# A change to a kernel

A Trainium2 kernel in raw Bass. Each change is traced through the code before it is run; then its result is given, and at the end why.

## The inputs

From the reference program:

~~~python
D_MODEL = 1024
BATCH = 1
SEQ = 512
DEPTH = 1
HEAD_DIM = 128
N_HEADS = D_MODEL // HEAD_DIM
GDN_HEADS = N_HEADS // 2
NSA_HEADS = N_HEADS - GDN_HEADS
GDN_WIDTH = GDN_HEADS * HEAD_DIM
NSA_WIDTH = NSA_HEADS * HEAD_DIM
GDN_CONV = 4
GDN_CHUNK = 64
CMP_BLOCK = 32
CMP_STRIDE = 16
SEL_BLOCK = 64
N_SELECT = 16
WINDOW = 512
Q_BLOCK = 128
D_FF = 2816
FFN_CONV = 3
N_GATES = 3
IN_SPLITS = (GDN_WIDTH, GDN_WIDTH, GDN_WIDTH, GDN_WIDTH, GDN_HEADS, GDN_HEADS,
             NSA_WIDTH, HEAD_DIM, HEAD_DIM, HEAD_DIM, HEAD_DIM, HEAD_DIM, HEAD_DIM,
             N_GATES * NSA_HEADS)
N_IN = 4 * GDN_WIDTH + 2 * GDN_HEADS + NSA_WIDTH + 6 * HEAD_DIM + N_GATES * NSA_HEADS
EPS = 1e-6
NEG_INF = -1e30
FORCE_BONUS = 1e4
CHUNK = 64
N_META = 16
META_PAD = (CHUNK - N_META % CHUNK) % CHUNK
RMS_EPS = 1e-6
GLA_HEADS = 4
GLA_DK = D_MODEL // 8
GLA_DV = D_MODEL // 4
GLA_GATE_RANK = 16
GLA_GATE_NORM = 16.0
GLA_QK = GLA_HEADS * GLA_DK
GLA_VW = GLA_HEADS * GLA_DV
def setup_inputs(seed=0):
    out = dict(first_inputs(seed))
    for name, value in second_inputs(seed + 1).items():
        if name != "x":
            out[name + "_2"] = value
    return out
def setup_inputs(seed=0):
    import zlib
    import numpy as np
    out = dict(_drawn_inputs(seed))
    spreads = {}
    factors = {'norm1_w': 4.274,
     'gdn_out_norm_w': 5.154,
     'nsa_q_norm_w': 8.0,
     'nsa_k_norm_cmp': 29.367,
     'nsa_k_norm_slc': 8.0,
     'nsa_k_norm_win': 8.0,
     'cmp_k_pos': 8.0,
     'cmp_v_pos': 61.259,
     'norm2_w': 3.692,
     'ffn_conv_b': 3.82,
     'gla_b_gate_2': 2.83,
     'gla_norm_w_2': 98.561,
     'ssd_d_2': 200.0,
     'ssd_norm_w_2': 182.304,
     'ln_final_w_2': 22.825,
     'ln_mix_w_2': 3.583,
     'ssd_conv_b_2': 32.753,
     'ln_ffn_w_2': 64.0}
    for name, (base, spread) in spreads.items():
        noise = np.random.default_rng([zlib.crc32(name.encode()), seed]).standard_normal(out[name].shape)
        drawn = base * np.exp(spread * noise) if base else spread * noise
        out[name] = __import__('jax').numpy.asarray(drawn.astype(out[name].dtype))
    for name, factor in factors.items():
        out[name] = (out[name] * factor).astype(out[name].dtype)
    return out
~~~

## The kernel

This version passes the check below. Parts that the changes do not touch are left out, as marked.

~~~python
import concourse.bass as bass
from concourse import mybir
from contextlib import ExitStack
F32 = mybir.dt.float32
R32 = mybir.dt.float32r
U32 = mybir.dt.uint32
ALU = mybir.AluOpType
ACT = mybir.ActivationFunctionType
AX = mybir.AxisListType
M, A_, S_ = ALU.mult, ALU.add, ALU.subtract
NEG = -1e30
EPS = 1e-6
class Mark:
    def __init__(self, name, sem, base):
        self.name, self.sem, self.base = name, sem, base
# ... lines 16 to 18 left out
    def wait_ge(self, mark, v):
        v += mark.base
        if v > self.met.get(mark.sem.name, 0):
            self.e.wait_ge(mark.sem, v)
            self.met[mark.sem.name] = v
    def then_inc(self, ins, mark):
        ins.then_inc(mark.sem, 1)
        self.sent[mark.name] = self.sent.get(mark.name, 0) + 1
        self.end = (mark, self.sent[mark.name])
    def settle(self):
        self.wait_ge(*self.end)
# ... lines 30 to 36 stand in the diff
    [("u_mm", 15), ("at_t", 48), ("go_mm", 4), ("gat_mm", 4), ("tM_mm", 4)],
    [("u_all", 15), ("g1_mm", 26), ("wS_mm", 3), ("ga_mm", 16), ("tB_mm", 4)],
    [("me_mm", 1), ("cmp2", 2), ("dc_mm", 2), ("g2_mm", 26), ("go_all", 4), ("gS_mm", 16), ("tBm_mm", 4)],
    [("at_pv", 16), ("go_mm2", 8), ("ss_mm", 32)],
    [("g3_mm", 26), ("gsq_mm", 4), ("cb_mm", 4)],
    [("gall", 4), ("sg_mm", 16)],
    [("scv", 1), ("st_sq", 40)],
    [("hi", 32), ("sco", 16), ("ge_u", 128)],
# ... lines 45 to 56 left out
    [("ada_sum", 22), ("go_rc", 4), ("r1", 8), ("fc", 44), ("qk_v", 8), ("glo", 2), ("G", 5), ("vm", 4), ("gk_m",
     4), ("om", 8), ("up", 8), ("raw0", 2), ("dt_v", 2), ("ctm", 8), ("gm", 8), ("r2", 8), ("pq", 16), ("seld", 8),
# ... lines 59 to 75 left out
class Sems:
    def __init__(self, nc, ctx):
        self.made = {}
        for row in CHAINS:
            sem, base = ctx.enter_context(nc.semaphore(row[0][0])), 0
# ... lines 81 to 99 left out
def together(*gens):
    for _ in weave(*gens):
# ... lines 102 to 121 left out
def flat(ap):
    return ap.rearrange("p a b -> p (a b)")
# ... lines 124 to 128 left out
def const_array():
# ... lines 130 to 154 left out
    return np.concatenate([a.astype(np.float32) for _, a in parts], axis=1)
# ... lines 156 to 162 left out
def build(nc, D, shapes):
    with ExitStack() as ctx:
        _build(nc, D, ctx)
def _plan():
    plan = []
    def want(name, lo, hi, n, parts=True):
        for i in range(lo, hi):
            plan.append((name, i, n, parts))
# ... lines 171 to 202 left out
    for g in range(4):
        want("xs2", 2 * g, 2 * g + 2, 2048)
        want("bc2", g, g + 1, 2048)
        want("z2", 2 * g, 2 * g + 2, 2048)
    want("gateb", 0, 4, 2048)
# ... lines 208 to 214 stand in the diff
def _build(nc, D, ctx):
    s = Sems(nc, ctx)
    def sb(name, shape, dt=F32, c=ctx):
        return c.enter_context(nc.sbuf_tensor(name, shape, dt))
    cst = sb("cst", [128, D["consts"].shape[1]])
    C = {k: cst[:, o:o + n] for k, (o, n) in CONST.items()}
    cols = sb("cols", [128, D["cols"].shape[1]])
    cc = {k: cols[:, o:o + n] for k, (o, n) in COLS.items()}
# ... lines 223 to 238 left out
    bank = [ctx.enter_context(nc.psum_tensor(f"bank{i}", [128, 512], F32)) for i in range(8)]
# ... lines 240 to 246 left out
    sd_ = nc.dram_tensor("score_spill", (4, 128, 2048), F32).ap()
    gd_ = nc.dram_tensor("gelu_spill", (64, 128, 2, ND), F32).ap()
    wd_ = nc.dram_tensor("weight_spill", (7, 64, 128, 2, 64), F32).ap()
    def norm_bufs(i, c):
        return ([sb(f"nt{j}_{i}", [128, 512], F32, c) for j in range(2)],
                [sb(f"nq{j}_{i}", [128, 512], F32, c) for j in range(3)],
# ... lines 253 to 302 left out
    with ExitStack() as ar:
        oT = sb("oT", [128, 8, 512], F32, ar)
        qk = sb("qk", [128, 8, 512], F32, ar)
        with ExitStack() as am:
# ... lines 307 to 311 left out
            msk = sb("msk", [128, 1024], U32, am)
# ... lines 313 to 326 left out
    lt, ltm = flat(oT[:, 0:4, :]), oT[:, 4, 0:64]
    g2w = oT[0:16, 5, :]
    glo = flat(oT[:, 6:8, :])[0:16, 0:528]
    ya = qk
    with ExitStack() as ar:
# ... lines 332 to 364 left out
        ysl = [sb(f"ysl{j}", [128, 2, 512], R32, ar) for j in range(3)]
        ya2 = sb("ya2", [128, 8, 512], F32, ar)
        mt = [sb(f"mt{j}", [128, 512], F32, ar) for j in range(3)]
        nb[3] = norm_bufs(3, ar)
        sb("up_to_raw", [128, 1532], F32, ar)
# ... lines 370 to 377 stand in the diff
        sr = sb("sr", [128, 256], F32, ar)
        top = sb("top", [128, 16, 16], F32, ar)
        tix = sb("tix", [128, 16, 16], U32, ar)
        best = sb("best", [128, 8, 16], F32, ar)
        pix = sb("pix", [128, 8, 16], U32, ar)
        pa = sb("pa", [128, 8, 16], U32, ar)
        paf = sb("paf", [128, 2, 128], F32, ar)
# ... lines 385 to 390 stand in the diff
        gst = [sb(f"gst{j}", [128, ND], F32, ar) for j in range(2)]
    cand = eq = s_[:, :, :].rearrange("p (h x) k -> p h (x k)", h=8)
    with ExitStack() as ar:
        gv = [sb(f"gv{j}", [128, 2, ND], F32, ar) for j in range(3)]
# ... lines 395 to 409 left out
    SLOT = {(n, i): k for k, (n, i, _, _) in enumerate(plan)}
# ... lines 411 to 416 left out
    def load(y, k):
# ... lines 418 to 423 left out
        y.e.dma_start(ring[k % 4][:, 0:n], D[name][i][:, 0:n]).then_inc(s(f"ring{k % 4}").sem, 16)
    def loads(y, name, lo, hi):
        for i in range(lo, hi):
            load(y, SLOT[name, i] + 4)
    def high(a, q):
# ... lines 429 to 433 left out
        a.then_inc(a.e.activation(wh[q % 2][:, 0:n], ring[k % 4][:, 0:n], ACT.Copy), s("whi"))
# ... lines 435 to 440 left out
    def next_high(a, name, i):
        if PART[SLOT[name, i]] + 2 < len(PART):
            high(a, PART[SLOT[name, i]] + 2)
# ... lines 444 to 446 left out
    def take(p, name, i):
        k = SLOT[name, i]
        if k in PART:
            p.wait_ge(s("parts"), PART[k] + 1)
            return wh[PART[k] % 2], wl[PART[k] % 2]
        p.wait_ge(s(f"ring{k % 4}"), 16 * (k // 4 + 1))
        return ring[k % 4]
    def gone(name, i, sem, v):
        k = SLOT[name, i]
        if k in PART:
            used[PART[k]] = (sem, v)
        else:
            freed[k] = (sem, v)
    def end_sc(a):
        a.then_inc(a.e.activation(dots[:, 0:1], C["ones"][:, 0:1], ACT.Copy), s("sc_end"))
    def end_ve(v):
        v.then_inc(v.e.memset(dots[:, 1:2], 0.0), s("ve_end"))
    def arrive(line, k):
        line.wait_ge(s("sc_end"), k)
        line.wait_ge(s("ve_end"), k)
    def mm(p, out, pairs, start=True, stop=True, check=True):
        for i, (l, r) in enumerate(pairs):
            ins = p.e.matmul(out, l, r, start=start and i == 0, stop=stop and i == len(pairs) - 1,
                             skip_group_check=not check)
        return ins
    def mm3(p, out, pairs, start=True, stop=True, check=True):
# ... lines 473 to 475 left out
        return mm(p, out, each, start, stop, check)
# ... lines 477 to 479 left out
    hk = lambda k: (hh[:, k, 16:528], hl[:, k, 16:528])
# ... lines 481 to 490 left out
    def dense(p, name, n0, n1, per, kt, rhs, ready, place, free, sem, v0, s0=0):
        for i in range(n0 // per, n1 // per):
            w = tiles(take(p, name, s0 + i), per, kt)
            if i == 0 and ready is not None:
                for a in range(per):
                    if free(a) is not None:
                        p.wait_ge(*free(a))
                for k in range(kt):
                    p.wait_ge(*ready(k))
                    for a in range(per):
                        ins = mm3(p, place(a), [(w(a, k), rhs(k))], k == 0, k == kt - 1)
                        if k == kt - 1:
                            p.then_inc(ins, sem)
                yield from range(per)
            else:
                for a in range(per):
                    n = i * per + a
                    if free(n) is not None:
                        p.wait_ge(*free(n))
                    p.then_inc(mm3(p, place(n), [(w(a, k), rhs(k)) for k in range(kt)]), sem)
                    yield n
            gone(name, s0 + i, sem, v0 + i * per + per)
    def run(g):
        for _ in g:
            pass
# ... lines 516 to 542 left out
    def norm_square(a, i, src, k, ready):
# ... lines 544 to 546 left out
        a.then_inc(a.e.activation(square_place(i, k)[:, :], src[:, k, :], ACT.Square), s("st_sq"))
# ... lines 548 to 568 left out
    def norm_roots(a, i, src):
        nt, nq, nr = nb[i]
        for k in range(8):
            if k >= 2:
                a.wait_ge(s("st_mm"), 8 * i + k - 1)
            a.then_inc(a.e.activation(nt[k % 2][:, :], src[:, k, :], ACT.Square), s("st_sq"))
# ... lines 575 to 592 left out
    def norm_ve(v, i, src, wcol, shift=None, out=None):
# ... lines 594 to 603 left out
        for k in range(8):
            if out is not None:
                v.then_inc(stt(v.e, out[:, k, :], src[:, k, :], wcol[:, k:k + 1], bank[6][:, :], M, M), s("fin"))
# ... lines 607 to 609 left out
            v.then_inc(stt(v.e, nq[k % 3][:, :], src[:, k, :], wcol[:, k:k + 1], bank[6][:, :], M, M), s("nq"))
# ... lines 611 to 614 left out
    h_ready = lambda i: lambda k: (s("h"), 8 * i + k + 1)
# ... lines 616 to 656 left out
    def first_sc(a):
        a.e.dma_start(cols[:, :], D["cols"]).then_inc(s("cols").sem, 16)
        a.e.dma_start(cst[:, :], D["consts"]).then_inc(s("consts").sem, 16)
        a.e.dma_start(mT[:, :, :], D["metaT"]).then_inc(s("meta").sem, 16)
        a.wait_ge(s("cols"), 16)
# ... lines 662 to 669 left out
    def first_ve(v):
        v.wait_ge(s("cols"), 16)
# ... lines 672 to 721 left out
    def units_square(a, x):
        for j in range(*UNITS[x]):
            src = unit[j][0]
            if j >= 4:
                a.wait_ge(s("u_mm"), j - 3)
            a.then_inc(a.e.activation(rs[j % 4][:, 0:src.shape[1]], src, ACT.Square), s("u_sq"))
# ... lines 728 to 731 left out
    def units_root(a, x):
        r, c, _ = units_at(x)
# ... lines 734 to 743 left out
    def units_scale(v, x):
        for j in range(*UNITS[x]):
            src, _, fac = unit[j]
            v.wait_ge(s("u_all"), j + 1)
            v.then_inc(stt(v.e, src, src, fac, bank[4 + j % 3][:, 0:src.shape[1]], M, M), s("u_fin"))
    cmp_in = lambda w: w[:, :].rearrange("p (a n) -> p a n", a=16)
    def compress_pe(p, c, half):
# ... lines 751 to 754 left out
        p.then_inc(mm(p, bank[3][:, 0:31], [(w[:, a, :], blk[:, 16 * half + a, :]) for a in range(16)],
                      half == 0, half == 1), s("cmp_h"))
        gone("cmpw1", 2 * c + half, s("cmp_h"), 2 * c + half + 1)
    def compressed_pe(p):
# ... lines 759 to 761 left out
        p.then_inc(mm(p, bank[3][:, 0:31], [(w2[:, 0:128], hidk[:, 0:31])], check=False), s("cmp2"))
        p.then_inc(mm(p, bank[3][0:31, 128:256], [(hid[:, 0:31], w2[:, 128:256])], check=False), s("cmp2"))
# ... lines 764 to 767 left out
    def blocks_ve(v, c):
        src = kvc[:, c, 0:512].rearrange("p (n s) -> p s n", s=16)
# ... lines 770 to 773 left out
        v.then_inc(v.e.tensor_tensor(blk[:, 0:16, :], src[:, :, 0:31], bc(pos[:, 0:16], 31), A_), s("ve"))
        v.then_inc(v.e.tensor_tensor(blk[:, 16:32, :], src[:, :, 1:32], bc(pos[:, 16:32], 31), A_), s("blk"))
# ... lines 776 to 779 left out
    def decay_pe(p):
# ... lines 781 to 783 left out
        p.then_inc(mm(p, bank[3][:, 0:16], [(C["upper"], g16)], check=False), s("dc_mm"))
        p.then_inc(mm(p, bank[3][:, 16:32], [(C["ones"], g16)], check=False), s("dc_mm"))
# ... lines 786 to 803 left out
    def decay_ve(v):
# ... lines 805 to 816 left out
        v.then_inc(v.e.tensor_copy(flat(sm["gc"][:, :, :]), bank[3][:, 0:16]), s("ve"))
        v.then_inc(v.e.tensor_copy(flat(sm["gt"][:, :, :]), bank[3][:, 16:32]), s("ve"))
# ... lines 819 to 833 left out
    def meta_high(a):
        a.wait_ge(s("me_v"), 2)
        a.then_inc(a.e.activation(hh[:, :, 0:16], q16[:, :, :], ACT.Copy), s("me_a"))
# ... lines 837 to 1014 left out
    READ = "AAADDDA"
# ... lines 1016 to 1043 left out
        for _ in range(j):
# ... lines 1045 to 1074 left out
    def lane_sc(a, j):
# ... lines 1076 to 1081 left out
        for _ in range(j):
            yield
        for i, what in enumerate(LANE):
# ... lines 1085 to 1100 left out
            elif what == "X0":
                a.then_inc(a.e.activation(t["X"], ps, ACT.Copy), sc)
            elif what == "w":
                a.then_inc(a.e.activation(t["wT"][:, :, :], ps, ACT.Copy), sc)
            else:
                a.then_inc(a.e.activation(t["u"][:, :, :], ps, ACT.Copy), sc)
# ... lines 1107 to 1111 left out
        for _ in range(j):
# ... lines 1113 to 1143 left out
    def chain_pe(p):
        lanes_read(p)
        for at in CHAIN:
# ... lines 1147 to 1166 left out
            elif what == "norm":
# ... lines 1168 to 1170 left out
                p.then_inc(column_sums(p, bank[3], flat(t["XT"][:, :, :]), True), s("go_mm"))
# ... lines 1172 to 1174 left out
    def chain_sc(a):
        for n in range(len(CHAIN)):
            yield
            for mt in range(4):
                t, at = chunk(mt), CHAIN_AT["norm", mt]
                if n == CHAIN_AT["out", mt]:
                    a.wait_ge(s("co_mm"), mt + 1)
                    a.then_inc(a.e.activation(t["out"], quad(bank[2][:, :]), ACT.Copy), s("c_o"))
# ... lines 1183 to 1187 left out
                if n == CHAIN_AT["all", mt] + 1:
                    a.wait_ge(s("go_m"), mt + 1)
                    a.then_inc(a.e.activation(hh[:, 0:4, 16 + 128 * mt:144 + 128 * mt], t["out"], ACT.Copy), s("go_hi"))
# ... lines 1191 to 1243 left out
    def attn_pe(p):
        for n in range(51):
# ... lines 1246 to 1270 left out
            if n >= 5 and n % 3 == 2:
# ... lines 1272 to 1282 left out
                p.then_inc(mm(p, pm[:, 128:256], pairs, check=False), s("at_pv"))
# ... lines 1284 to 1288 left out
    def attn_sc(a):
        for n in range(51):
# ... lines 1291 to 1308 left out
            if n >= 5 and n % 3 == 2:
# ... lines 1310 to 1312 left out
                a.then_inc(a.e.activation(hh[:, 4 + h, 16 + 128 * mt:144 + 128 * mt], pm[:, 128:256], ACT.Copy), s("at_hi"))
# ... lines 1314 to 1324 left out
                v.then_inc(v.e.tensor_reduce(s4[:, 0:1], ps[:, 0:span_of(n)], AX.X, ALU.max), s("ve"))
# ... lines 1326 to 1394 left out
    def ffn_sc(a):
# ... lines 1396 to 1408 left out
        for half in range(2):
            for n in range(22):
# ... lines 1411 to 1414 left out
                else:
# ... lines 1416 to 1418 left out
                    a.then_inc(a.e.activation(ffh[:, n // 2, :], fcv[t % 6][:, :], ACT.Copy), s("fhi"))
# ... lines 1420 to 1477 left out
    def gla_in_pe(p):
        p.wait_ge(s("me_h"), 1)
        for i in range(4):
            w = tiles(take(p, "qk2", i), 2, 8)
            for y in range(2):
                n = 2 * i + y
                if n == 0:
                    for k in range(8):
                        p.wait_ge(*h_ready(2)(k))
# ... lines 1487 to 1490 left out
                elif 2 <= n < 4:
                    p.then_inc(mm3(p, bank[n][:, :], [(w(y, k), hk(k)) for k in range(8)]), s("qk_mm"))
# ... lines 1493 to 1504 left out
        def decays():
            p.wait_ge(s("g2w"), 16)
            for h in range(4):
                p.wait_ge(*((s("glo"), 2) if h < 2 else (s("G"), h - 1)))
                p.then_inc(mm(p, bank[4 + h % 2][:, :], [(g2w[:, 128 * h:128 * h + 128], glo[:, 16:528])]), s("G_mm"))
            for h in range(4):
                ins = mm(p, bank[7][:, 256 + 16 * h:272 + 16 * h], [(g2w[:, 128 * h:128 * h + 128], glo[:, 0:16])],
                         check=False)
# ... lines 1513 to 1531 left out
    def gla_in_sc(a):
        arrive(a, 4)
        for n in range(4):
            a.wait_ge(s("qk_mm"), n + 1)
            a.then_inc(a.e.activation(qk[:, n, :], bank[n % 4][:, :], ACT.Copy, scale=128 ** -0.5), s("qk_a"))
# ... lines 1537 to 1542 left out
        for i in range(4):
            for j in range(4):
                a.wait_ge(s("vt_mm"), 4 * i + j + 1)
                a.then_inc(a.e.activation(vt[:, j, 256 * i:256 * i + 256], bank[j][:, 0:256], ACT.Copy), s("vt"))
# ... lines 1547 to 1555 left out
    def gla_in_ve(v):
# ... lines 1557 to 1563 left out
                v.then_inc(v.e.tensor_copy(km[:, n - 4, :], ps[:, 0:16]), s("ve"))
# ... lines 1565 to 1569 left out
        for x in range(2):
            v.wait_ge(s("glo_mm"), x + 1)
            v.wait_ge(s("xsp"), 16)
# ... lines 1573 to 1593 left out
    def logs_sc(a):
        a.wait_ge(s("xsp"), 16)
# ... lines 1596 to 1650 left out
        v.then_inc(v.e.tensor_copy(glg[h % 2][:, :].unsqueeze(2), by8(eG)[:, :, 63:64]), s("ve"))
# ... lines 1652 to 1663 left out
    def gscan_pe(p):
# ... lines 1665 to 1683 left out
        for h in range(5):
# ... lines 1685 to 1695 left out
            if here:
# ... lines 1697 to 1703 left out
                p.then_inc(mm(p, bank[1][:, 0:256], [(kdmt[:, :], vm[:, 256 * h:256 * h + 256])]), s("gS0_mm"))
# ... lines 1705 to 1745 left out
    def gscan_sc(a):
        def copied(b, dv):
            a.wait_ge(s("go_mm2"), 2 * b + dv + 1)
            a.then_inc(a.e.activation(oT[:, 2 * b + dv, :], bank[4 + dv][:, :], ACT.Copy), s("go_c"))
# ... lines 1750 to 1778 left out
        for k in range(8):
            a.wait_ge(s("om"), k + 1)
            a.then_inc(a.e.activation(oh[:, k, :], oT[:, k, :], ACT.Copy), s("oh"))
# ... lines 1782 to 1857 left out
    def gates_pe(p):
        for t in range(16):
# ... lines 1860 to 1868 left out
            p.then_inc(mm3(p, bank[6 + x][:, :], [(w(x, k), hk(k)) for k in range(4, 8)], start=False), s("ga_mm"))
# ... lines 1870 to 1935 left out
    def project_pe(p, T):
# ... lines 1937 to 1944 left out
        if T == 6:
            p.wait_ge(s("up"), 8)
            p.wait_ge(s("dt_av"), 1)
            p.then_inc(mm(p, bank[3][:, 0:160], [(C["cum64"], flat(av[:, :, :]))], check=False), s("dt_c"))
            p.then_inc(mm(p, bank[3][:, 160:320], [(C["same64"], flat(av[:, :, :]))], start=False, check=False), s("dt_c"))
            p.then_inc(mm(p, bank[5][:, 0:256], [(C["ones"], al2)]), s("dt_e"))
# ... lines 1951 to 2011 left out
    def project_sc(a, T):
        g, i = (T - 1) // 20, (T - 1) % 20
        if 0 <= T - 1 < 80:
            ps = bank[(T - 1) % 2]
            if i < 12:
# ... lines 2017 to 2022 left out
                a.then_inc(a.e.activation(raw[n % 2][:, 3 + 264 * x:267 + 264 * x], ps[:, 0:264], ACT.Copy), s("pj_x"))
# ... lines 2024 to 2049 left out
    def decays_sc(a, T):
# ... lines 2051 to 2065 left out
        if T == 9:
            a.wait_ge(s("dt_e"), 1)
            a.then_inc(a.e.activation(flat(eal[:, :, :]), bank[5][:, 0:256], ACT.Exp), s("dt_x"))
    def project_turn_sc(a, g, i):
        xsg, Bt, ps = sets[g % 2]["xsg"], sets[g % 2]["Bt"], bank[2]
        if i in (6, 8, 10, 12):
# ... lines 2072 to 2075 left out
            a.then_inc(a.e.activation(xsg[:, :, 128 * n:128 * n + 128], quad(ps[:, :]), ACT.Copy), s("pj_t"))
        elif i == 14:
# ... lines 2078 to 2082 left out
            a.then_inc(a.e.activation(xsm, ps[0:16, :], ACT.Copy), s("pj_tM"))
        elif i == 16:
            a.wait_ge(s("tB_mm"), g + 1)
            a.then_inc(a.e.activation(Bt[:, :, :], quad(ps[:, :]), ACT.Copy), s("pj_tB"))
        elif i == 18:
# ... lines 2088 to 2090 left out
            a.then_inc(a.e.activation(Bm[:, :], ps[0:16, 0:128], ACT.Copy), s("pj_tBm"))
# ... lines 2092 to 2121 left out
    def decays_ve(v, T):
# ... lines 2123 to 2143 left out
        if T == 7:
            v.wait_ge(s("dt_c"), 2)
            v.then_inc(v.e.tensor_copy(flat(ac[:, :, :]), bank[3][:, 0:160]), s("ve"))
            v.settle()
            v.then_inc(ts(v.e, nac[:, :, :], ac[:, 0:4, :], -1.0, M), s("ve"))
            v.then_inc(tt(dtx, bank[3][:, 160:320], flat(ac[:, :, :]), S_), s("dt_v"))
# ... lines 2150 to 2156 left out
            v.then_inc(v.e.tensor_copy(te[:, 8, :], x[:, 4, :]), s("ve"))
# ... lines 2158 to 2220 left out
    def scan_sc(a, t, o):
# ... lines 2222 to 2239 left out
        elif j == 3 and fin_at(g, o):
            for n in fin_at(g, o):
# ... lines 2242 to 2246 left out
                a.then_inc(a.e.activation(fin_place(g, n)[:, 0, :], fin_bank(g, n)[:, :], ACT.Copy,
# ... lines 2248 to 2332 left out
    def ssd_sc(a):
        for T in range(TICKS):
# ... lines 2335 to 2337 left out
            if T - 1 in LAST:
                next_high(a, *LAST[T - 1])
        end_sc(a)
# ... lines 2341 to 2361 left out
    def out2_pe(p):
        for k in range(12):
            h_, l_ = take(p, "upssd", k // 2)
# ... lines 2365 to 2373 left out
            gone("upssd", k // 2, s("usk"), k + 1)
        for n in range(8):
            w = tiles(take(p, "upssd", 6 + n // 4), 4, 4)
            p.then_inc(mm3(p, ob[n][:, :], [(w(n % 4, k), ys_part(p, 12 + k)) for k in range(4)], start=False), s("us"))
            gone("upssd", 6 + n // 4, s("us"), n + 1)
        w = tiles(take(p, "wout2", 0), 2, 8)
        for k0, k1 in ((0, 7), (7, 8)):
            for n in range(2):
                for k in range(k0, k1):
                    p.wait_ge(s("ml"), k + 1)
                    ins = mm3(p, ob[n][:, :], [(w(n, k), hk(k))], k == 0, k == 7)
                if k1 == 8:
                    p.then_inc(ins, s("w2"))
        gone("wout2", 0, s("w2"), 2)
        run(dense(p, "wout2", 2, 8, 2, 8, hk, None, lambda n: ob[n][:, :], lambda n: None, s("w2"), 0))
        norm_pe(p, 3)
    def out2_sc(a):
        for i in range(6):
            next_high(a, "upssd", i)
        for n in range(8):
            a.wait_ge(s("gm"), n + 1)
            a.then_inc(a.e.activation(hh[:, n, 16:528], mt[n % 3][:, :], ACT.Copy), s("mh"))
            if n in (4, 7):
                next_high(a, "upssd", 6 if n == 4 else 7)
        arrive(a, 7)
        r2 = lambda k: (s("r2"), k + 1)
        for i in range(3):
            next_high(a, "wout2", i)
# ... lines 2402 to 2406 left out
        next_high(a, "wout2", 3)
        norm_root(a, 3)
        norm_high(a, 3)
        end_sc(a)
    def out2_ve(v):
# ... lines 2412 to 2417 left out
        arrive(v, 7)
        v.wait_ge(s("ya2"), 16)
        for n in range(8):
# ... lines 2421 to 2424 left out
            v.then_inc(tt(m, m, ya2[:, n, :], A_), s("gm"))
# ... lines 2426 to 2435 left out
            norm_add(v, 3, n - 1)
            if n in (1, 3, 5):
                next_low(v, "wout2", n // 2)
        norm_mean(v, 3)
# ... lines 2440 to 2472 stand in the diff
            v.wait_ge(s("wq_mm"), n + 1)
# ... lines 2474 to 2509 stand in the diff
                          rep(top[:, 2 * h + 1, :], 16), A_), s("ve"))
        v.settle()
# ... lines 2512 to 2518 stand in the diff
            v.then_inc(ts(v.e, pa[:, :, :], pix[:, :, :], by, op), s("ve"))
            v.settle()
            v.then_inc(v.e.tensor_copy(paf[:, x, :], flat(pa[:, :, :])), s("ve"))
        yield
        for c in range(2):
# ... lines 2524 to 2530 left out
            for h in range(8):
                e3 = eq[:, h, :].rearrange("p (k a) -> p k a", k=16)
                v.then_inc(tt(e3, e3, rep(top[:, 2 * h + c, :], 16), M), s("ve"))
# ... lines 2534 to 2541 left out
        v.then_inc(tt(w3, best[:, :, :], best[:, :, 0:1].to_broadcast([128, 8, 16]), S_), s("wdf"))
        v.wait_ge(s("wex"), j + 1)
        v.then_inc(v.e.tensor_reduce(red8[:, 0, :], w3, AX.X, A_), s("ve"))
# ... lines 2545 to 2547 left out
        v.then_inc(tt(w3, w3, bc(red8[:, 1, :], 16), M), s("wsel"))
        if j == 0:
            v.then_inc(stt(v.e, gsel[0:GT, 0, :], sel[0:GT, 0, :], 128.0, sel[0:GT, 1, :], M, A_), s("gsel"))
            v.wait_ge(s("wsel"), 1)
# ... lines 2552 to 2565 stand in the diff
    def hot_pe(p, j):
        yield
        yield
        p.wait_ge(s("wsel"), j + 1)
        if j:
            p.wait_ge(s("ijw"), j)
        for c in range(3):
            ins = tr(p, bank[4][:, 128 * c:128 * c + 128], sel[:, c, :])
        p.then_inc(ins, s("ijw_mm"))
        yield
        yield
        yield
        for t, q in quads(j):
            if t >= 3:
                p.wait_ge(s("stg"), t - 2)
            p.wait_ge(s("ab"), t + 1)
            for z in range(4):
                ins = mm(p, bank[5 + t % 3][:, 128 * z:128 * z + 128], [(Ah[t % 3][:, z, :], Bh[t % 3][:, z, :])],
                         start=z == 0, check=False)
            p.then_inc(ins, s("ab_mm"))
            yield
        yield
# ... lines 2588 to 2593 stand in the diff
                a.wait_ge(s(f"wst{b % 2}"), 64 * (b // 2))
            a.wait_ge(s("ab_mm"), t + 1)
            a.then_inc(a.e.activation(place[:, :, 4 * (q % 16):4 * (q % 16) + 4].rearrange("p j t -> p t j"),
                                      quad(bank[5 + t % 3][:, :]), ACT.Copy), s("stg"))
            yield
        yield
    def hot_ve(v, j):
        for _ in range(3):
# ... lines 2602 to 2605 left out
        v.then_inc(v.e.tensor_copy(flat(ijw[:, :, :]), bank[4][:, 0:384]), s("ijw"))
# ... lines 2607 to 2617 left out
        for _ in range(3):
            yield
    def hot_sy(y, j):
        for _ in range(5):
# ... lines 2622 to 2631 left out
        yield
    def choose(top, hot, start):
        yield from top(0)
        for j in range(3):
            yield from weave((hot(j), 1), (top(j + 1), 0.75))
# ... lines 2637 to 2643 stand in the diff
        yield from choose(lambda j: top_ve(v, j), lambda j: hot_ve(v, j), start_ve(v))
    def choose_sy(y):
        yield from choose(lambda j: top_sy(y, j), lambda j: hot_sy(y, j), start_sy(y))
    def u_pe(p):
        for t in range(128):
            if t % 2 == 0:
                w = tiles(take(p, "u", t // 2), 2, 8)
# ... lines 2651 to 2654 left out
            p.then_inc(mm3(p, bank[t % 4][:, 0:ND], [(w(t % 2, k), hkd(k)) for k in range(4, 8)], start=False), s("u_t"))
            if t % 2:
                gone("u", t // 2, s("u_t"), t + 1)
            yield
    def u_sc(a):
        for t in range(128):
            yield
            if t % 2:
                next_high(a, "u", t // 2)
            a.wait_ge(s("u_t"), t + 1)
# ... lines 2665 to 2675 left out
    def u_sy(y):
        for t in range(128):
            if t % 2 == 0:
                loads(y, "u", t // 2, t // 2 + 1)
            yield
# ... lines 2681 to 2693 stand in the diff
        together((u_ve(v), 1), (choose_ve(v), CHOOSE))
    vbank = [bank[(4 + d) % 8] for d in range(8)]
    def fetch(y, i):
        if i < 3:
            y.wait_ge(s("ab_mm"), 112)
# ... lines 2699 to 2714 left out
    def upper(a, i):
        a.wait_ge(s("gw"), i + 1)
        if i >= 2:
            a.wait_ge(s("v_mm"), i - 1)
        a.then_inc(a.e.activation(ph[i % 2][:, :, :], gv[i % 3][:, :, :], ACT.Copy), s("ph"))
# ... lines 2720 to 2730 left out
    def turned_sc(a, x):
        a.wait_ge(s("hT_mm"), x + 1)
        a.then_inc(a.e.activation(hT[:, 512 * x:512 * x + 512], bank[4][:, :], ACT.Copy), s("hT"))
    def gather_po(g):
# ... lines 2735 to 2738 left out
        for n in range(128):
            if n >= 4:
                g.wait_ge(s("gd"), n - 3)
            g.e.indirect_dma_start(ub[n % 4][:, :], None, D["urow" if n < 64 else "vrow"],
# ... lines 2743 to 2771 left out
    def start_idle():
        for _ in range(6):
            yield
    def start_sy(y):
        for i in range(3):
            fetch(y, i)
        yield from start_idle()
    def start_pe(p):
        p.wait_ge(s("ijw"), 4)
        turned_pe(p, 0)
        yield
        yield
        yield
        p.wait_ge(s("hT"), 1)
        turned_pe(p, 1)
        yield
        yield
        yield
# ... lines 2790 to 2801 left out
    def start_ve(v):
        for _ in range(5):
# ... lines 2804 to 2808 left out
    def v_pe(p):
        p.wait_ge(s("stg"), 112)
        p.wait_ge(s("hT"), 2)
        for i in range(64):
            h_, l_ = take(p, "v", i)
            p.wait_ge(s("pl"), i + 1)
            for d in range(8):
# ... lines 2816 to 2821 left out
                if i == 62:
                    p.wait_ge(s("gd"), 128)
                    for x in range(2):
                        ins = mm(p, vbank[d][:, 0:GT], [(acc[:, 128 * d:128 * d + 128], ident[:, GT * x:GT * x + GT])],
                                 start=False, check=False)
                if i == 63:
                    p.then_inc(ins, s("vd"))
            if i < 63:
                p.then_inc(ins, s("v_mm"))
            gone("v", i, s("v_mm") if i < 63 else s("vd"), i + 1 if i < 63 else 8)
# ... lines 2832 to 2844 left out
    def v_ve(v):
# ... lines 2846 to 2854 left out
        for d in range(8):
            v.wait_ge(s("vd"), d + 1)
# ... lines 2857 to 2860 left out
    def v_sy(y):
        y.e.dma_start(x3[:, :, :], xd_).then_inc(s("x3").sem, 16)
        for i in range(64):
            if i < 60:
                loads(y, "v", i, i + 1)
            if i + 3 < 64:
                fetch(y, i + 3)
        for d in range(8):
            y.wait_ge(s("fin"), d + 1)
            y.e.dma_start(D["out"][:, d, :], fin[:, d, :]).then_inc(s("out").sem, 16)
# ... lines 2871 to 2883 left out
    def scalar(e):
# ... lines 2885 to 2892 left out
        score_sc(a)
# ... lines 2894 to 2907 left out
    def sync(e):
        y = Line(e)
        y.e.dma_start(x0[:, :, :], D["xT"]).then_inc(s("x0").sem, 16)
        for k in range(4):
            load(y, k)
        loads(y, "ada", 0, 8)
        for name, lo, hi in (("win1", 0, 2), ("cmpw1", 0, 1), ("win1", 2, 3), ("cmpw1", 1, 2), ("win1", 3, 5),
# ... lines 2915 to 2917 left out
            loads(y, name, lo, hi)
# ... lines 2919 to 2923 left out
        loads(y, "ada", 12, 24)
        loads(y, "wout1", 0, 2)
        arrive(y, 3)
        y.e.dma_start(x1[:, :, :], D["xT"]).then_inc(s("x1").sem, 16)
        loads(y, "wout1", 2, 4)
        for half in range(2):
            loads(y, "wup", 11 * half, 11 * half + 11)
            loads(y, "wdn", 8 * half, 8 * half + 8)
        loads(y, "qk2", 0, 2)
        y.wait_ge(s("rd"), 16)
        y.e.dma_start(xd_, x1[:, :, :]).then_inc(s("xsp").sem, 16)
        arrive(y, 4)
        y.e.dma_start(msk[:, :], D["masks"]).then_inc(s("msk").sem, 16)
        y.wait_ge(s("xsp"), 16)
        y.e.dma_start(g2w, D["gate2w"]).then_inc(s("g2w").sem, 16)
        loads(y, "qk2", 2, 4)
        loads(y, "glow", 0, 1)
        loads(y, "v2", 0, 4)
        for t in range(16):
            if t % 2 == 0:
                loads(y, ("gout2", "gatea")[t // 8], t % 8 // 2, t % 8 // 2 + 1)
# ... lines 2945 to 2955 left out
        loads(y, "upgla", 0, 4)
# ... lines 2957 to 2959 left out
        loads(y, "dt2", 0, 1)
        def group(g):
            loads(y, "xs2", 2 * g, 2 * g + 2)
            loads(y, "bc2", g, g + 1)
            loads(y, "z2", 2 * g, 2 * g + 2)
        for g in range(4):
            group(g)
        loads(y, "gateb", 0, 2)
# ... lines 2968 to 2975 left out
        loads(y, "gateb", 2, 4)
        arrive(y, 7)
# ... lines 2978 to 2981 left out
        for i in range(6):
            if i < 3:
                for k in (2 * i + 6, 2 * i + 7):
                    y.wait_ge(s("usk"), k - 5)
                    part(k)
            loads(y, "upssd", i, i + 1)
        y.wait_ge(s("us"), 8)
        y.e.dma_start(x2[:, :, :], xd_).then_inc(s("x2").sem, 16)
# ... lines 2990 to 3002 stand in the diff
        g = Line(e)
        gather_po(g)
    with nc.Block() as block:
        block.gpsimd(pool)
        block.tensor(tensor)
# ... lines 3008 to 3010 left out
def _layout(I):
# ... lines 3012 to 3059 left out
    o["wq"] = fm(g["peer_w_q_2"], 2)
    o["subk"] = np.ascontiguousarray(g["peer_sub_keys_2"].reshape(16, 128, 128).transpose(2, 0, 1)).reshape(1, 128, 2048)
# ... lines 3062 to 3090 left out
    o["cols"] = np.ascontiguousarray(np.concatenate([a for _, a in parts], axis=1))
# ... lines 3092 to 3095 left out
def kernel(**inputs):
    import numpy as _np
    import concourse.bacc as _bacc
    from concourse import mybir as _mybir
    from concourse.bass_utils import run_bass_kernel_spmd as _run
    arrays = _layout(inputs)
    nc = _bacc.Bacc("TRN2", target_bir_lowering=False, num_devices=1)
    D = {}
    for name, a in arrays.items():
        D[name] = nc.dram_tensor("in_" + name, a.shape, _mybir.dt.from_np(a.dtype), kind="ExternalInput").ap()
    D["out"] = nc.dram_tensor("out_0", (128, 8, 512), _mybir.dt.float32, kind="ExternalOutput").ap()
    build(nc, D, None)
# ... lines 3108 to 3110 left out
~~~

## The check

Each version is built for the chip and then run in the instruction-level simulator with its race detector on. The run must end, and the outputs must be finite and agree with the reference within bounds. A version can fail by a data race, a semaphore race, a deadlock, NaN or inf, wrong values, a read of memory that it has not written, or a refusal by the build. The simulator fills memory that was never written with NaN and refuses most reads of bytes that still belong to an earlier tile.

## Change 1, to the kernel above

~~~diff
--- before.py
+++ after.py
@@ -30,7 +30,7 @@
 CHAINS = [
     [("ada_w", 2), ("w1", 24), ("at_s", 48), ("kV_mm", 3), ("ff", 68), ("qk_mm", 12), ("glo_mm", 2), ("vt_mm", 16),
      ("gk_t", 4), ("up_mm", 8), ("dt_mm", 1), ("x_mm", 48), ("gb_mm", 8), ("usk", 12), ("us", 8), ("w2", 8),
-     ("wq_mm", 16), ("sco_mm", 16), ("u_t", 128), ("v_mm", 63), ("vd", 8)],
+     ("wq_mm", 16), ("u_t", 128), ("v_mm", 63), ("vd", 8)],
     [("ada", 22), ("G_mm", 5), ("vm_mm", 4), ("gkd_mm", 4), ("t_mm", 16), ("ijw_mm", 4)],
     [("cmp_h", 4), ("tm_mm", 5), ("g0_mm", 26), ("co_mm", 4), ("gS0_mm", 4), ("dt_c", 2), ("dt_e", 1), ("z_mm", 32),
      ("ab_mm", 112)],
@@ -208,7 +208,6 @@
     want("upssd", 0, 8, 2048)
     want("wout2", 0, 4, 2048)
     want("wq", 0, 8, 2048)
-    want("subk", 0, 1, 2048, False)
     want("u", 0, 64, 2048)
     want("v", 0, 64, 2048)
     return plan
@@ -370,8 +369,9 @@
         ysl = [sb(f"ysl{j}", [128, 2, 512], R32, ar) for j in range(3, 6)] + ysl
     dtx, al2, xsm = xd[:, 0:160], flat(sg[:, :, :])[:, 0:256], flat(dg[:, :, :])[0:16, :]
     with ExitStack() as ar:
+        sb("choice_lists", [128, 8192], F32, ar)
         pqT = sb("pqT", [128, 16, 512], F32, ar)
-        ssg = [sb(f"ssg{j}", [128, 2048], F32, ar) for j in range(2)]
+        sall = {j: sb(f"sall{j}", [128, 16, 128], F32, ar) for j in (2, 3, 0, 1)}
     gsel = sb("gsel", [128, 2, 128], U32)
     with ExitStack() as ar:
         s_ = sb("s_", [128, 16, 128], F32, ar)
@@ -385,6 +385,8 @@
         sel = sb("sel", [128, 3, 128], F32, ar)
         ijw = sb("ijw", [128, 3, 128], F32, ar)
         red8 = sb("red8", [128, 2, 8], F32, ar)
+        tops = [top, cols[:, 0:256].rearrange("p (n k) -> p n k", n=16), top, top]
+        tixs = [tix, cst[:, 256:512].bitcast(U32).rearrange("p (n k) -> p n k", n=16), tix, tix]
         Ah = [sb(f"Ah{j}", [128, 4, 128], F32, ar) for j in range(3)]
         Bh = [sb(f"Bh{j}", [128, 4, 128], F32, ar) for j in range(3)]
         stage = [sb(f"stage{j}", [128, 128, 64], F32, ar) for j in range(2)]
@@ -2440,33 +2442,54 @@
         next_low(v, "wout2", 3)
         norm_ve(v, 3, x2, cc["lnffn"])
         end_ve(v)
+    def score_part(p, n):
+        if n == 0:
+            p.wait_ge(s("subk"), 16)
+        p.wait_ge(s("pq"), n + 1)
+        if n >= 4:
+            p.wait_ge(s("sco"), n - 3)
+        for j in range(4):
+            ins = mm(p, bank[4 + n % 4][:, 128 * j:128 * j + 128], [(pqT[:, n, 128 * j:128 * j + 128], s_[:, n, :])],
+                     start=j == 0, check=False)
+        p.then_inc(ins, s("sco_mm"))
     def score_pe(p):
-        run(dense(p, "wq", 0, 16, 2, 8, hk, h_ready(3), lambda n: bank[n % 4][:, :],
-                  lambda n: (s("pq"), n - 3) if n >= 4 else None, s("wq_mm"), 0))
-        sk = take(p, "subk", 0)[:, 0:2048].rearrange("p (a n) -> p a n", a=16)
-        p.wait_ge(s("pq"), 16)
+        for n in dense(p, "wq", 0, 16, 2, 8, hk, h_ready(3), lambda n: bank[n % 4][:, :],
+                       lambda n: (s("pq"), n - 3) if n >= 4 else None, s("wq_mm"), 0):
+            if n >= 2:
+                score_part(p, n - 2)
+        score_part(p, 14)
+        score_part(p, 15)
+    def score_sc(a):
+        arrive(a, 8)
+        for n in range(16):
+            if n >= 2 and n % 2 == 0:
+                next_high(a, "wq", n // 2 - 1)
+            if n >= 2:
+                scores_sc(a, n - 2)
+        next_high(a, "wq", 7)
+        scores_sc(a, 14)
+        scores_sc(a, 15)
+        a.wait_ge(s("xsp"), 32)
+        end_sc(a)
+    def scores_sc(a, n):
+        a.wait_ge(s("sco_mm"), n + 1)
         for j in range(4):
-            for q in range(4):
-                if j:
-                    p.wait_ge(s("sco"), 4 * j + q - 3)
-                for x in range(4):
-                    n = 4 * q + x
-                    ins = mm(p, bank[4 + q][:, 128 * x:128 * x + 128], [(pqT[:, n, 128 * j:128 * j + 128], sk[:, n, :])],
-                             start=x == 0, check=False)
-                p.then_inc(ins, s("sco_mm"))
-        gone("subk", 0, s("sco_mm"), 16)
-    def score_sc(a):
-        for i in range(8):
-            next_high(a, "wq", i)
-        arrive(a, 8)
-        a.wait_ge(s("xsp"), 32)
-        for j in range(4):
-            for q in range(4):
-                a.wait_ge(s("sco_mm"), 4 * j + q + 1)
-                if j >= 2:
-                    a.wait_ge(s(f"ssp{j % 2}"), 16)
-                a.then_inc(a.e.activation(ssg[j % 2][:, 512 * q:512 * q + 512], bank[4 + q][:, :], ACT.Copy), s("sco"))
-        end_sc(a)
+            ins = a.e.activation(sall[j][:, n, :], bank[4 + n % 4][:, 128 * j:128 * j + 128], ACT.Copy)
+        a.then_inc(ins, s("sco"))
+    def top16(v, vals, idx, src, scratch):
+        v.settle()
+        v.then_inc(v.e.max(vals[:, 0:8], src), s("ve"))
+        v.settle()
+        v.then_inc(v.e.max_index(idx[:, 0:8], vals[:, 0:8], src), s("ve"))
+        v.then_inc(v.e.match_replace(scratch, vals[:, 0:8], src, -3e38), s("ve"))
+        v.settle()
+        v.then_inc(v.e.max(vals[:, 8:16], scratch), s("ve"))
+        v.settle()
+        v.then_inc(v.e.max_index(idx[:, 8:16], vals[:, 8:16], scratch), s("ve"))
+    def early_ve(v, n):
+        v.wait_ge(s("sco"), n + 1)
+        for j in range(2):
+            top16(v, tops[j][:, n, :], tixs[j][:, n, :], sall[j][:, n, :], sr[:, 0:128])
     def score_ve(v):
         arrive(v, 8)
         for n in range(16):
@@ -2474,36 +2497,33 @@
             v.then_inc(v.e.tensor_copy(pqT[:, n, :], bank[n % 4][:, :]), s("pq"))
             if n % 2:
                 next_low(v, "wq", n // 2)
+            if n >= 3:
+                early_ve(v, n - 3)
+        for n in range(13, 16):
+            early_ve(v, n)
         end_ve(v)
-    def top_idle():
-        for _ in range(3 + 8 + 1 + 8 + 1 + 6 + 1):
+    EARLY = 2
+    def top_idle(j):
+        for _ in range((11 if j >= EARLY else 0) + 1 + 8 + 1 + 6 + 1):
             yield
     def top_sc(a, j):
         w3 = sel[:, 2, :].rearrange("p (h k) -> p h k", h=8)
-        for _ in range(3 + 8 + 1 + 8 + 1 + 6):
+        for _ in range((11 if j >= EARLY else 0) + 1 + 8 + 1 + 6):
             yield
         a.wait_ge(s("wdf"), j + 1)
         a.then_inc(a.e.activation(w3, w3, ACT.Exp), s("wex"))
         yield
     def top_ve(v, j):
         tt = v.e.tensor_tensor
-        def top16(vals, idx, src, scratch):
-            v.settle()
-            v.then_inc(v.e.max(vals[:, 0:8], src), s("ve"))
-            v.settle()
-            v.then_inc(v.e.max_index(idx[:, 0:8], vals[:, 0:8], src), s("ve"))
-            v.then_inc(v.e.match_replace(scratch, vals[:, 0:8], src, -3e38), s("ve"))
-            v.settle()
-            v.then_inc(v.e.max(vals[:, 8:16], scratch), s("ve"))
-            v.settle()
-            v.then_inc(v.e.max_index(idx[:, 8:16], vals[:, 8:16], scratch), s("ve"))
-        for _ in range(3):
-            yield
-        v.wait_ge(s("sload"), 16 * (j + 1))
-        for n in range(16):
-            top16(top[:, n, :], tix[:, n, :], s_[:, n, :], sr[:, 0:128])
-            if n % 2:
+        top, tix = tops[j], tixs[j]
+        if j >= EARLY:
+            for _ in range(3):
                 yield
+            v.wait_ge(s("sload"), 16 * (j - EARLY + 1))
+            for n in range(16):
+                top16(v, top[:, n, :], tix[:, n, :], s_[:, n, :], sr[:, 0:128])
+                if n % 2:
+                    yield
         v.settle()
         for h in range(8):
             v.then_inc(tt(cand[:, h, :].rearrange("p (a b) -> p a b", a=16), bc(top[:, 2 * h, :], 16),
@@ -2512,7 +2532,7 @@
         v.then_inc(v.e.tensor_copy(top[:, :, :], tix[:, :, :]), s("ve"))
         yield
         for h in range(8):
-            top16(best[:, h, :], pix[:, h, :], cand[:, h, :], sr[:, :])
+            top16(v, best[:, h, :], pix[:, h, :], cand[:, h, :], sr[:, :])
             yield
         for x, (op, by) in enumerate(((ALU.logical_shift_right, 4), (ALU.bitwise_and, 15))):
             v.settle()
@@ -2552,14 +2572,11 @@
             v.then_inc(v.e.tensor_copy(gsel[0:GT, 1, :].bitcast(F32), sel[0:GT, 2, :]), s("gsel"))
         yield
     def top_sy(y, j):
-        if j:
+        if j >= EARLY:
             y.wait_ge(s("seld"), 2 * j)
-        else:
-            arrive(y, 9)
-            y.wait_ge(s("ssp0"), 32)
-            y.wait_ge(s("ssp1"), 32)
-        y.e.dma_start(s_[:, :, :], sd_[j].rearrange("p (a b) -> p a b", a=16)).then_inc(s("sload").sem, 16)
-        yield from top_idle()
+            y.wait_ge(s(f"ssp{j % 2}"), 16)
+            y.e.dma_start(s_[:, :, :], sd_[j].rearrange("p (a b) -> p a b", a=16)).then_inc(s("sload").sem, 16)
+        yield from top_idle(j)
     def quads(j):
         return [(32 * j + q - 16, q) for q in range(16 if j == 0 else 0, 32)]
     WST = 256, 192
@@ -2588,6 +2605,9 @@
     def hot_sc(a, j):
         for _ in range(5):
             yield
+        if j == 0:
+            a.wait_ge(s("ssp0"), 16)
+            a.wait_ge(s("ssp1"), 16)
         for t, q in quads(j):
             b, place = t // 16, stage[t // 16 % 2]
             if b >= 2:
@@ -2637,7 +2657,7 @@
         yield from hot(3)
         yield from start
     def choose_pe(p):
-        yield from choose(lambda j: top_idle(), lambda j: hot_pe(p, j), start_pe(p))
+        yield from choose(top_idle, lambda j: hot_pe(p, j), start_pe(p))
     def choose_sc(a):
         yield from choose(lambda j: top_sc(a, j), lambda j: hot_sc(a, j), start_sc(a))
     def choose_ve(v):
@@ -2681,13 +2701,11 @@
             y.wait_ge(s("ge_u"), t + 1)
             y.e.dma_start(gd_[t // 2][:, t % 2, :], gst[t % 2][:, :]).then_inc(s(f"gst{t % 2}").sem, 16)
             yield
-    CHOOSE = 1.05
+    CHOOSE = 0.96
     def experts_pe(p):
         together((u_pe(p), 1), (choose_pe(p), CHOOSE))
     def experts_sc(a):
         arrive(a, 9)
-        a.wait_ge(s("ssp0"), 32)
-        a.wait_ge(s("ssp1"), 32)
         together((u_sc(a), 1), (choose_sc(a), CHOOSE))
     def experts_ve(v):
         arrive(v, 9)
@@ -2990,13 +3008,14 @@
         loads(y, "upssd", 6, 8)
         loads(y, "wout2", 0, 4)
         loads(y, "wq", 0, 1)
+        y.wait_ge(s("gm"), 8)
+        y.e.dma_start(s_[:, :, :], D["subk"][0].rearrange("p (a n) -> p a n", a=16)).then_inc(s("subk").sem, 16)
         y.wait_ge(s("r2"), 8)
         y.e.dma_start(xd_, x2[:, :, :]).then_inc(s("xsp").sem, 16)
         loads(y, "wq", 1, 8)
-        for j in range(4):
-            y.wait_ge(s("sco"), 4 * j + 4)
-            y.e.dma_start(sd_[j], ssg[j % 2][:, :]).then_inc(s(f"ssp{j % 2}").sem, 16)
-        loads(y, "subk", 0, 1)
+        y.wait_ge(s("sco"), 16)
+        for j in (2, 3):
+            y.e.dma_start(sd_[j], flat(sall[j][:, :, :])).then_inc(s(f"ssp{j % 2}").sem, 16)
         together((u_sy(y), 1), (choose_sy(y), CHOOSE))
         v_sy(y)
     def pool(e):
~~~

### Trace

**Step 1. The hunks in order.**
- CHAINS: "sco_mm" leaves the TensorE row. It is still used through `s("sco_mm")`.
- `_plan`: the subk slot goes, so u and v slots move down by one.
- Buffers: spacer `choice_lists` 32 KiB; `pqT`; `sall` 2, 3, 0, 1 at 8 KiB each in place of `ssg`.
- `tops`/`tixs`: entry 1 lies in `cols[:, 0:256]` and `cst[:, 256:512]`.
- `score_pe`, `score_sc`, `score_ve`: scores run two values of `n` behind the queries, in banks 4 to 7; lists for j=0,1 are made early; the `xsp` wait moves to the end.
- `top_idle`, `top_sc`, `top_ve`, `top_sy`: 11 fewer steps for j<2.
- `hot_sc`: waits ssp0 and ssp1 at j=0. `experts_sc` drops its ssp waits; CHOOSE becomes 0.96.
- `sync`: subk goes straight into `s_` after gm 8; only sall 2 and 3 are spilled.

**Step 2. Semaphores.** TensorE now issues wq_mm and sco_mm alternately, so sharing one counter by ranges would be wrong; removal from the row separates them. Does `s("sco_mm")` still resolve? The lookup lines are left out, but names built from f-strings such as `s(f"ring{k % 4}")` and `s(f"ssp{j % 2}")` use the same call. "sco" keeps 16 increments: one per n against the old 4×4, matching `("sco", 16)`. ssp0 receives one DMA (j=2), ssp1 one (j=3), so waits of 16 are full counts. sload gets 16 at j=2 and 32 at j=3, matching `16 * (j - EARLY + 1)`. subk has one DMA and one wait of 16.

**Step 3. Ring.** `loads` takes slot+4. Before, wq 0..7 and subk together loaded wq4..wq7, subk and u0..u3: nine calls reaching u3. Now wq 0..7 load wq4..wq7, u0..u3, eight calls reaching u3. u and v continue from there, and v 59 loads v63. subk was declared with False, so the PART numbering does not move.

**Step 4. Deadlock in the score phase.** Tile 0 emits both products, then yields 0 and 1; no score yet. At n=2 `score_part(p, 0)` waits subk 16 and pq 1. VectorE n=0 needs wq_mm 1 only. ScalarE at n=2 does `next_high(wq, 0)`, needing wq_mm 2, then score 0. Tile 2 (n=4) needs that high part and VectorE's low part at n=1; both precede any wait on a later score. Middle: n=8 needs `next_high(2)`, at ScalarE n=6, after scores 3, which PE produced at n=5. The VectorE low part for it is at n=5, after `early_ve(1)` at n=4, which needs sco 2. Last: n=14 needs `next_high(5)` at ScalarE n=12, behind score 9, issued by PE at n=11. Scores 14 and 15 close the loops. No cycle appears.

**Step 5. Does the subk load block SyncE?** It waits gm 8, then r2 8 as before. gm comes from out2_ve, which needs x2-independent inputs and ya2, both requested earlier. The old order already had SyncE waiting on r2 8 at this point.

**Step 6. Banks.** Queries use banks 0..3, scores 4..7. Bank 6 served norm 3; score 0 waits pq 1, which VectorE sends only after `arrive(v, 8)`, so norm reads are over. Reuse at n=4 waits sco 1, attached to the fourth activation of n=0; ScalarE is a strict FIFO in the Trainium skill's PSUM page, so the first three reads precede it. In one bank `start=j == 0` clears the written bits once; columns j=1..3 are disjoint and find clear bits, so they overwrite, as that page describes. u_pe reuses bank 0..3 after pq 16, waited by `score_part(p, 15)`.

**Step 7. Overlap between the two arenas.** From a common base: spacer 0–32768, pqT –65536, sall2 –73728, sall3 –81920, sall0 –90112, sall1 –98304. Second: gsel –1024, `s_` –9216, sr –10240, top –11264, tix –12288, best, pix, pa –13824, paf –14848, sel –16384, ijw –17920, red8 –17984, Ah –24128, Bh –30272, stage –63040 and –95808, then gst. So early writes to sr, top, tix and `s_` stay in the spacer. stage1 covers sall2 and sall3, which DMAs still read: closed by `a.wait_ge(s("ssp0"), 16)` and ssp1 before the first stage write. gst touches sall1 only, read by VectorE; `arrive(a, 9)` covers it. This is why removing the experts_sc waits is sound.

**Step 8. `s_` lifetime.** subk is read until sco_mm 16. `cand`, an alias of `s_`, is first written after `arrive(v, 9)`, and sc_end 9 follows sco 16. The j=2 reload waits seld 4 and ssp0 16, hence after both earlier lists. The bytes under `s_` at gm 8 belong to the prior arena. Its full layout is left out; ysl is done by us 8, and ya2 by gm 8. mt lies above the 16 KiB ya2 in allocation order, so `s_`, ending at 9216, stays below it if the arenas share their base.

**Step 9. The moved xsp wait.** Formerly it stood before the ssg writes; now pqT and sall reach 32768–98304 before it. Does x2 lie there while its spill reads it? x2's declaration is left out. The old pqT wrote 0–32768 without that wait, and `a.wait_ge(s("xsp"), 32)` still precedes end_sc. The printed lines show no overlap.

**Step 10. cols and cst.** Early writes start after arrive 8, when norm 3 has used lnffn. Later readers are the final norm weight, ident, ones and iota; their offsets are left out. `end_sc` also reads `C["ones"]` during this time. The columns chosen, 0:256 and 256:512, cannot be tested here. Types fit: U32 indices by bitcast, fp32 values, VectorE on SBUF.

**Step 11. top16 and the steps.** Each settle waits the newest VectorE increment; sr is rewritten only after the previous user. `tops[1]` is separate, so j=1's early list survives j=0; j=2 refills `top` after j=0 is finished in order. Yields per j<2: 1+8+1+6+1 = 17 on idle, and 16 plus 1 in top_sc; the same function serves PE and SyncE.

**Step 12. Weighing.** No printed line shows a fault. The riskiest access is stage over sall2/3, closed by the ssp waits in hot_sc. The residue is x2 against pqT/sall (a race) and the borrowed columns (wrong values), both in unseen lines. The forecast is a pass.

Verdict before the run: it passes the check (chance of passing: 70 in 100).

### Result

The version passed the check.

## Why change 1 passed

A near version failed with a data race:

~~~text
PsumBankConflict: PSUM bank conflict (core 0): DVE READ(bank3) and the earlier PE WRITE(bank3) both use PSUM bank 3, partitions 0-31, and nothing orders them: the earlier instruction is PE instruction #8688 and engine DVE is only synchronized with PE instructions through #8685.
Prior Instruction I-10315 :  PE Matmult out=[dt.float32@bank3_set:[[512, 128], [1, 512]]] in=[dt.float32r@hh_set+16:[[4224, 128], [1, 512]], dt.float32r@wl1_set+1024:[[2048, 128], [1, 128]]] start_tensor_calc=False stop_tensor_calc=False tile_size=(128, 128) tile_position=(0, 0) 
[cut]
~~~

From that version to this one:

~~~diff
--- before.py
+++ after.py
@@ -31,5 +31,5 @@
     [("ada_w", 2), ("w1", 24), ("at_s", 48), ("kV_mm", 3), ("ff", 68), ("qk_mm", 12), ("glo_mm", 2), ("vt_mm", 16),
      ("gk_t", 4), ("up_mm", 8), ("dt_mm", 1), ("x_mm", 48), ("gb_mm", 8), ("usk", 12), ("us", 8), ("w2", 8),
-     ("wq_mm", 16), ("sco_mm", 16), ("u_t", 128), ("v_mm", 63), ("vd", 8)],
+     ("wq_mm", 16), ("u_t", 128), ("v_mm", 63), ("vd", 8)],
     [("ada", 22), ("G_mm", 5), ("vm_mm", 4), ("gkd_mm", 4), ("t_mm", 16), ("ijw_mm", 4)],
     [("cmp_h", 4), ("tm_mm", 5), ("g0_mm", 26), ("co_mm", 4), ("gS0_mm", 4), ("dt_c", 2), ("dt_e", 1), ("z_mm", 32),
~~~

The weakest place is the new interleaving in `score_pe`: after the first tile TensorE raises `wq_mm` and `sco_mm` alternately. Names in one `CHAINS` row share a semaphore; `wait_ge` only adds `mark.base`. So one row is safe only if each name's increments finish before the next name's begin. That rule comes from the code. In the passing row `("wq_mm", 16)` is followed directly by `("u_t", 128)`, so `sco_mm` no longer counts there.

The near version kept `("sco_mm", 16)` in the row. Counted from wq_mm's base, queries 0, 1 and 2 give 3 and `score_part(p, 0)` gives 4. VectorE's `v.wait_ge(s("wq_mm"), n + 1)` for n=3 wants 4, so a score releases it before query 3 is accumulated in bank 3. The message fits: DVE READ(bank3) is ordered only through PE #8685, while #8688 is a `wl1_set+1024` matmul at `hh_set+16`, which is k=0, second output of a tile. Two PE instructions lie between, as they would if #8688 were the third product of one `mm3`. That the pair is n=3, and #8685 the last score matmul, is likely; the message names neither.

In the kernel before the change the shared row was safe, because all `wq` products were issued before the first score, behind `p.wait_ge(s("pq"), 16)`.

On a chip. No chip run of this version is shown, and a pass in the simulator leaves that open.

The trace in hindsight. Step 2 decided it: it said that alternating `wq_mm` and `sco_mm` on one counter by ranges would be wrong, and that leaving the row separates them; the near run shows that fault. Step 2's lookup of `s("sco_mm")`, step 8's shared arena base, step 9's place of x2 and step 10's offsets in `cols` and `cst` rested on left-out lines. The pass settles, for the simulator, that the name resolves, that x2's spill does not race with pqT or sall, and that the borrowed columns do no harm to the checked values. Step 12 named the stage writes as riskiest rather than the counter.

To carry over. When a change interleaves two producers whose counts occupy successive ranges of one semaphore, count the total at each wait, and check that the names no longer share that semaphore.
